# A change to a kernel

A Trainium2 kernel in raw Bass. Each change is traced through the code before it is run; then its result is given, and at the end why.

## The inputs

From the reference program:

~~~python
D_MODEL = 1024
BATCH = 1
SEQ = 512
DEPTH = 2
N_META = 16
NORM_EPS = 1e-6
SSM_D_INNER = 2 * D_MODEL
SSM_HEAD_DIM = 64
SSM_HEADS = SSM_D_INNER // SSM_HEAD_DIM
SSM_GROUPS = 4
SSM_HEADS_PER_GROUP = SSM_HEADS // SSM_GROUPS
SSM_STATE = 128
SSM_CONV = 4
SSM_CHUNK = 256
SSM_CONV_DIM = SSM_D_INNER + 2 * SSM_GROUPS * SSM_STATE
SSM_IN_DIM = SSM_D_INNER + SSM_CONV_DIM + SSM_HEADS
SB_HEAD_DIM = 64
SB_HEADS = D_MODEL // SB_HEAD_DIM
SB_WIDTH = SB_HEADS * SB_HEAD_DIM
SB_Q_BLOCK = 128
D_FF = 256 * ((8 * D_MODEL // 3 + 255) // 256)
FFN_CONV = 3
HEAD_DIM = 64
FOX_HEADS = 8
RET_HEADS = 8
FOX_WIDTH = FOX_HEADS * HEAD_DIM
RET_WIDTH = RET_HEADS * HEAD_DIM
EVEN_MIX_WIDTH = FOX_WIDTH + RET_WIDTH
FOX_Q_BLOCK = 128
RET_CHUNK = 128
EVEN_SIZES = (FOX_WIDTH, FOX_WIDTH, FOX_WIDTH, FOX_HEADS, RET_WIDTH, RET_WIDTH, RET_WIDTH, EVEN_MIX_WIDTH)
EVEN_IN = sum(EVEN_SIZES)
EVEN_SPLITS = tuple(int(v) for v in np.cumsum(EVEN_SIZES)[:-1])
NSA_HEADS = 16
def setup_inputs(seed=0):
    out = dict(first_inputs(seed))
    for name, value in second_inputs(seed + 1).items():
        if name != "x":
            out[name + "_2"] = value
    return out
def setup_inputs(seed=0):
    import zlib
    import numpy as np
    out = dict(_drawn_inputs(seed))
    spreads = {}
    factors = {'kv_norm': 4.857,
     'sb_norm': 8.0,
     'ffn_norm': 2.926,
     'ffn_conv_b': 2.876,
     'even_b_f_2': 42.352,
     'even_gn_g_2': 2.894,
     'odd_norm_g_2': 3.478,
     'odd_b_gate_2': 7.019,
     'odd_pe_k_2': 8.0,
     'odd_pe_v_2': 3.523}
    for name, (base, spread) in spreads.items():
        noise = np.random.default_rng([zlib.crc32(name.encode()), seed]).standard_normal(out[name].shape)
        drawn = base * np.exp(spread * noise) if base else spread * noise
        out[name] = jnp.asarray(drawn.astype(out[name].dtype))
    for name, factor in factors.items():
        out[name] = (out[name] * factor).astype(out[name].dtype)
    return out
~~~

## The kernel

This version passes the check below. Parts that the changes do not touch are left out, as marked.

~~~python
from contextlib import ExitStack
import numpy as np
import concourse.bass as bass
from concourse import mybir
F32 = mybir.dt.float32
ACT = mybir.ActivationFunctionType
ALU = mybir.AluOpType
AX = mybir.AxisListType
P = 128
D = 1024
KD = D // P
META = 16
S = 512
L = META + S
LH = L // 2
SKIP = META - 2
L1 = L - SKIP
BANK = 512
# ... lines 19 to 21 left out
GROUPS = 4
# ... lines 23 to 32 left out
RETH = 8
# ... lines 34 to 63 left out
def ssd_order():
    def projections(g):
        return [("B", g, 0), ("C", g, 0)] + [("x", g, j) for j in range(4)]
    def through(g, tiles):
        out = [("carry", g, 0)]
        then = [("z", g + 1, 0), ("bt", g + 1, 0)] if g + 1 < GROUPS else []
# ... lines 70 to 119 left out
STREAM = [("ssd", len(SSD_UNITS)), ("ffn0a", 11), ("down0a", 8), ("ffn0b", 11), ("down0b", 8),
# ... lines 121 to 123 left out
          ("ev_z", 4), ("eout", 4),
          ("od_q", 4), ("od_kc", 1), ("od_vc", 1), ("od_ks", 1), ("od_kw", 1), ("od_vs", 1),
          ("od_vw", 1), ("od_z", 4), ("ck", 2), ("cv", 2), ("oout", 4)]
TILES = [("ssd", len(SSD_M)), ("ffn0a", 22), ("down0a", 8), ("ffn0b", 22), ("down0b", 8),
# ... lines 128 to 130 left out
         ("ev_z", 6), ("eout", 8),
# ... lines 132 to 139 left out
MIX = [(kind, t, part) for t in range(RETH // 2)
# ... lines 141 to 169 left out
def build(nc, x_in, stream, down, params_in, tables_in, out):
    ctx = ExitStack()
    with ctx:
        def sb(name, shape):
            return ctx.enter_context(nc.sbuf_tensor(name, shape, F32))
# ... lines 175 to 182 left out
        def sem(name):
            if name not in sems:
                sems[name] = ctx.enter_context(nc.semaphore(name))
            return sems[name]
# ... lines 187 to 189 left out
        uT, uT_at = sb_at("uT", [P, KD, L])
        sq = sb("sq", [P, 2, L])
# ... lines 192 to 202 left out
        PD = ctx.enter_context(nc.psum_tensor("PD", [P, 2, BANK], F32))
        def prm(name, rows=P):
            at, n = PARAMS[name]
            return par[0:rows, at:at + n]
# ... lines 207 to 223 left out
        round_over("uT", uT_at, 0, KD * L)
# ... lines 225 to 229 left out
        def r32(ap, first=None):
            for at, cols, t in rounded[ap.tensor.name]:
                if at == first or first is None and at <= ap.offset < at + cols:
                    return bass.AP(tensor=t, offset=ap.offset - at if at else ap.offset,
                                   ap=((cols, P),) + tuple(ap.ap)[1:])
        def split(ap, first=None):
            return r32(ap, first).bitcast(F32)
# ... lines 237 to 240 left out
        yh, yl = (arena[:, n * KD * S:(n + 1) * KD * S].rearrange("p (k l) -> p k l", k=KD) for n in range(2))
# ... lines 242 to 265 left out
        PD_flat = PD[:, :, :].rearrange("p a b -> p (a b)")
# ... lines 267 to 333 left out
        def y_high(g):
# ... lines 335 to 347 left out
        def decays(e):
            return ssd["Dm"][:, e % 4, :] if e % 4 < 2 else sq[:, e % 4 - 2, 0:512]
# ... lines 350 to 353 left out
        def sb_z(u, e):
            return [PC[:, e, 0:432], PS[e][:, 0:416], PS[e][:, BANK:2 * BANK]][u % 3]
        def sb_out(j):
            return PD[:, :, :].rearrange("p a b -> p (a b)")[:, 2 * BANK - L:2 * BANK]
        vT = arena[:, sbm["W"].offset:sbm["W"].offset + KD * L].rearrange("p (k l) -> p k l", k=KD)
# ... lines 359 to 367 stand in the diff
            kind, _, part = MIX[n]
            ret = kind == "ret"
            tiles = ([(0, 0)], [(1, 0), (3, 384)], [(2, 0)]) if ret else ([(3, 0)], [(2, 0), (0, 384)], [(1, 0)])
            return [(a, at, S - P * a if ret else P * (a + 1)) for a, at in tiles[part]]
        def mix_x_of(n):
# ... lines 373 to 387 left out
        uT_flat = uT[:, :, :].rearrange("p k l -> p (k l)")
        od_table = uT_flat[:, 0:4 * S].rearrange("p (n e c) -> p n e c", n=2, e=2)
        def od_table_of(t, e):
            return od_table[:, t % 2, e, :] if t else sq[:, e, 0:S]
# ... lines 392 to 402 left out
        uv = uT[:, :, 0:S]
# ... lines 404 to 416 left out
        def _(sp):
            def load_stage(stage, n, first_unit=0):
# ... lines 419 to 422 left out
                def load(it, r, first):
                    if in_run:
                        h = H0[stage] + r
                        slot, ready = raw_slot(h), raw_ready[h % HS]
                        if run_start and first and r < HS:
                            sp.wait_ge(ps_full, M0[stage])
                        elif not first or h >= HS:
                            done, value = rest_done(h - 2)
                            sp.wait_ge(done, value if first else it * R + value)
                    else:
# ... lines 433 to 435 left out
                        if not first:
                            sp.wait_ge(ps_full, it * per + used_up(U0[stage] + r) - per)
                        elif stage == "ck":
                            done, value = rest_done(H0["od_z"] + 2 + r)
                            sp.wait_ge(done, value)
                        elif stage == "cv":
                            sp.wait_ge(ps_full, M0["ck"] + r)
                        elif before in RUN_OF:
                            sp.wait_ge(ps_full, M0[stage])
                        elif n_ >= R:
                            sp.wait_ge(ps_full, used_up(U0[stage] + r - R))
                    sp.dma_start(slot[:, 0:width],
                                 src[bass.ds(it * R + src0 + r, 1), :, :].rearrange("a p n -> (a p) n")
                                 ).then_inc(ready, 16)
                if stage == "ssd":
                    load(0, 1, True)
                    sp.dma_start(par[:, PAR_A:], params_in[:, PAR_A:]).then_inc(sem("loaded_b"), 16)
# ... lines 453 to 456 left out
                if full > 1:
                    with sp.Fori(1, full) as it:
# ... lines 459 to 464 left out
            def stage_start(stage):
                at = names.index(stage)
                return names[at - 1] if at else stage
            sp.dma_start(par[:, 0:PAR_A], params_in[:, 0:PAR_A]).then_inc(loaded, 16)
            sp.dma_start(raw_slot(0), stream[0:1, :, :].rearrange("a p n -> (a p) n")).then_inc(raw_ready[0], 16)
# ... lines 470 to 489 stand in the diff
                            sp.wait_ge(h_upd, H_BASE["even"] + KD)
                        sp.dma_start(ev["decay"].rearrange("p a b -> p (a b)"), tables_in[:, at:at + 2 * S]
                                     ).then_inc(sem("decay_in"), 16)
                if stage == "eout":
                    load_stage("eout", 4, 2)
                if stage == "od_vw":
                    load_stage("od_z", 1)
                    sp.wait_ge(sem("pad2"), 1)
                    for which, (raw, moved) in enumerate((("kc", 1), ("vc", 1), ("ks", 0), ("kw", 0))):
                        sp.wait_ge(sem("odk_full"), 2 * which + 2)
                        for gg in range(NG):
                            src = odr[raw][DH * (gg % 2):DH * (gg % 2) + DH, gg // 2, :]
                            if moved:
                                dst = od["A2"][:, which, gg, :, :].rearrange("p j c -> p (j c)")
                                w = CB + 2
                                sp.dma_start(dst[0:DH, :], src).then_inc(sem("dup"), 16)
                                sp.dma_start(dst[DH:P, 0:15 * w], src[:, w:16 * w]).then_inc(sem("dup"), 16)
                                sp.dma_start(dst[DH:P, 15 * w:15 * w + CB], src[:, 1:1 + CB]).then_inc(sem("dup"), 16)
                            else:
                                dst = od["ksd" if raw == "ks" else "kwd"][:, gg, :]
                                sp.dma_start(dst[0:DH, :], src).then_inc(sem("dup"), 16)
                                sp.dma_start(dst[DH:P, :], src).then_inc(sem("dup"), 16)
                if stage == "od_z":
                    sp.wait_ge(sem("dup"), 16 * 10 * NG)
                    at, n = TABLES["cmp_bias"]
                    sp.dma_start(od["cmp_bias"].rearrange("p a b -> p (a b)"), tables_in[:, at:at + n]
                                 ).then_inc(sem("loaded_b"), 16)
            for k in range(0, KD, 2):
                sp.wait_ge(sem("out_full"), k + 2)
                sp.dma_start(out.rearrange("p (k l) -> p k l", k=KD)[:, k:k + 2, :], uv[:, k:k + 2, :]).then_inc(stored, 16)
            sp.wait_ge(stored, 16 * KD // 2)
        @block.tensor
        def _(pe):
# ... lines 523 to 527 left out
            def stats(name, width, tokens=False):
# ... lines 529 to 532 left out
                busy({"ffn0": 3, "ffn1": 4, "even": 4, "odd": 4}.get(name, 0), PD[:, 0, :])
                pe.wait_ge(sem("total_full"), NORM[name] + 1)
                if name == "even":
                    mm(PC[:, 1, 0:S], ones, sq[:, 1, 0:S], start=True, stop=True)
                for a, b in pieces(width):
                    last = mm(pc[:, v0 + a:v0 + b], ones, sd[:, a:b], start=True, stop=True)
                if tokens:
                    for t, at in enumerate(range(0, width, P)):
                        n = min(P, width - at)
                        last = mm(PD[0:n, 0, t:t + 1], sd[:, at:at + n], ones[:, 0:1], start=True, stop=True)
                last.then_inc(sem("sum_done"), 1)
            def three(out_, a, ah, b, bh, start, stop):
                mm(out_, r32(ah), r32(bh), start=start, stop=False)
                mm(out_, r32(ah), r32(b), start=False, stop=False)
                return mm(out_, r32(a), r32(bh), start=False, stop=stop)
# ... lines 548 to 586 left out
            def sel(g, e):
                h = HPG * g + e
                return pick[0:96, h:h + 1].to_broadcast([96, P])
# ... lines 590 to 594 left out
            def pe_step(what, g, j):
# ... lines 596 to 612 left out
                elif what in ("B", "C", "x", "z"):
# ... lines 614 to 618 left out
                    project("ssd", 0, 1, M, unit, KD, mcol, uT, uh, first).then_inc(ps_full, 1)
                elif what == "s":
# ... lines 621 to 623 left out
                    project("ssd", 0, 1, M, unit, 4, P * (j % 4), x_of(g), y_high(g),
# ... lines 625 to 706 left out
            def ffn_pe(i):
                n = ffn_width(i)
                for half, part in enumerate("ab"):
                    if half == 0:
                        project_units(f"ffn{i}{part}", range(FIRST), uT[:, :, 0:n], uh[:, :, 0:n],
# ... lines 712 to 848 left out
            def late_gate(stage, m):
                if m == 0:
                    unit_ready(stage, 0, 3)
                project(stage, 0, 2 * R, 6 + m, 3, KD, m * P, uv, uhs, tile=PD[:, m, :]).then_inc(sem("late_z"), 1)
# ... lines 853 to 885 left out
            def fox_outputs(n):
# ... lines 887 to 890 left out
                if part == 0 and t:
                    pe.wait_ge(sem("y_raw"), 2 * t - 1)
# ... lines 893 to 912 left out
            def group_mean(t):
                pe.wait_ge(sem("go_full"), t + 1)
                mm(PD[:, 1, :], ev["mean"], ev["go"], start=True, stop=True).then_inc(sem("gm_full"), 1)
            late_gate("ev_z", 0)
            pe.wait_ge(sem("ev_full"), 9)
# ... lines 918 to 923 left out
            pe.wait_ge(sem("zs_full"), 8)
# ... lines 925 to 936 left out
            project_units("eout", 4, yl, yh, (sem("y_full"), [2 * k if k < 4 else 2 * k - 7 for k in range(KD)]))
# ... lines 938 to 963 left out
            def compressed():
# ... lines 965 to 970 left out
                pe.wait_ge(sem("zs_full"), 15)
# ... lines 972 to 1018 left out
            def odd_outputs(n):
# ... lines 1020 to 1022 left out
                if n == 0:
                    pe.wait_ge(sem("od_full"), 5)
                    pe.wait_ge(sem("zs_full"), 16)
# ... lines 1026 to 1058 left out
            project_units("oout", 4, yl, yh, (sem("y_full"), 8))
            stats("last", S)
        @block.scalar
        def _(act):
            A = nc.scalar.activation
            act.wait_ge(loaded, 16)
            def hand_over(name, h, k, high=None):
                width = h.shape[2]
                act.wait_ge(h_upd, H_BASE[name] + k + 1)
                if high is not None:
                    A(r32(high[:, k, 0:width]), h[:, k, :], ACT.Copy, scale=gain_of(name, k)).then_inc(sem("uh_full"), 1)
# ... lines 1070 to 1075 left out
                else:
                    if k >= 2:
                        act.wait_ge(sem("sq_seen"), SQ_BASE[name] + k - 1)
                    A(sq[:, k % 2, 0:width], h[:, k, :], ACT.Square).then_inc(sq_full, 1)
            def deviation(name, width, tokens=False):
# ... lines 1081 to 1094 left out
                if tokens:
                    full = width // P
                    A(rstd_t[:, 0:full], PD[:, 0, 0:full], ACT.Sqrt, bias=bias, scale=1.0 / D)
                    if width % P:
                        n = width % P
                        A(rstd_t[0:n, full:full + 1], PD[0:n, 0, full:full + 1], ACT.Sqrt, bias=bias[0:n], scale=1.0 / D)
                if name == "even":
                    A(sq[:, 1, 0:S], PC[:, 1, 0:S], ACT.Sqrt, bias=prm("eps"), scale=1.0 / D)
                signal(act, sd_full)
            def high_part(stage, it, r):
# ... lines 1105 to 1111 left out
                if real in WEIGHT_GAIN:
                    for k in range(KD):
                        cols = slice(256 * k, 256 * k + 256)
                        last = A(r32(high_slot(h)[:, cols]), raw_slot(h)[:, cols], ACT.Copy,
                                 scale=prm(WEIGHT_GAIN[real])[:, k:k + 1])
                    last.then_inc(sem("high_full"), 1)
                else:
                    A(r32(high_slot(h)[:, 0:width]), raw_slot(h)[:, 0:width], ACT.Copy).then_inc(sem("high_full"), 1)
# ... lines 1120 to 1124 left out
            def high_piece(h, n):
# ... lines 1126 to 1128 left out
                last = A(r32(high_slot(h)[:, cut]), raw_slot(h)[:, cut], ACT.Copy)
                if n == PIECES - 1:
                    last.then_inc(sem("high_full"), 1)
            def watch(stage, n_tiles, per_unit, each=None):
                for r in range(n_tiles // per_unit):
                    tile_wait(act, stage, 0, n_tiles, (r + 1) * per_unit - 1)
                    high_next(stage, 0, r)
                    if each:
                        for j in range(r * per_unit, (r + 1) * per_unit):
                            each(j)
            high_part("ssd", 0, 0)
            for k in range(KD):
                if k % 2 == 0:
                    act.wait_ge(sem(f"x_in{k // 2}"), 16)
                A(r32(uh[:, k, :]), hT[:, k, :], ACT.Copy, scale=prm("ssd_norm")[:, k:k + 1]).then_inc(sem("uh0_full"), 1)
                if k >= 2:
                    act.wait_ge(sem("sum_seen"), k - 1)
                A(sq[:, k % 2, :], hT[:, k, :], ACT.Square).then_inc(sem("square_full"), 1)
            high_part("ssd", 0, 1)
            def act_step(what, g, j):
# ... lines 1149 to 1185 left out
                elif what == "bt":
                    act.wait_ge(ps_full, M + 1)
                    A(ssd["Btok"][0:META, 0, :], t[0:META, BANK:BANK + P], ACT.Copy)
                    A(ssd["Btok"][:, 1:5, :].rearrange("p a b -> p (a b)"), t[:, 0:BANK], ACT.Copy)
# ... lines 1190 to 1204 left out
                elif what == "pair":
# ... lines 1206 to 1208 left out
                    A(r32(y_high(g)[:, j, :], 0), x, ACT.Copy, scale=prm("gate_norm")[:, 4 * g + j:4 * g + j + 1]
# ... lines 1210 to 1220 left out
            def ffn_act(i):
# ... lines 1222 to 1224 left out
                for half, part in enumerate("ab"):
                    stage = f"ffn{i}{part}"
                    n0 = DK * (2 * i + half)
                    for r in range(DK):
                        for m, raw in ((0, "rawg"), (1, "rawv")):
                            if raw_tile(i, half, r, m) >= 0:
                                tile_wait(act, stage, 0, 2 * R, 2 * r + m)
                                A(ffn[raw][:, FCONV - 1:FCONV - 1 + n],
                                  tile_of(stage, 2 * r + m)[:, first_column(n):first_column(n) + n], ACT.Copy)
# ... lines 1234 to 1238 left out
                        if half == 0 and r < 2:
                            for k in range(4 * r, 4 * r + 4):
                                act.wait_ge(sem("n_raw"), 8 * i + k + 1)
                                A(r32(uh2[:, k, 0:n], NORMED), sq[:, k % 2, 0:n], ACT.Copy).then_inc(sem("nh_full"), 1)
# ... lines 1243 to 1252 left out
            for t, at in enumerate(range(0, L, P)):
                n = min(P, L - at)
                tile_wait(act, "vt", 0, 2, t)
                A(sbm["v"][0:n, t, :], tile_of("vt", t)[0:n, :], ACT.Copy).then_inc(free_of("vt", t), 1)
# ... lines 1257 to 1272 left out
            def sb_high(j):
                act.wait_ge(sem("o_full"), j + 1)
                A(r32(oh[:, j, :], 0), sb_out(j), ACT.Copy).then_inc(sem("oT_high"), 1)
# ... lines 1276 to 1301 left out
            def silu_z(stage, z, base, n=8):
                for j in range(n):
                    act.wait_ge(sem("zs_full"), base + j + 1)
# ... lines 1305 to 1307 left out
            def late_silu(z, base, j):
                act.wait_ge(sem("zs_full"), base + j + 1)
                A(z[:, j, :], z[:, j, :], ACT.Silu)
            silu_z("ev_z", ev["z"], 0, 6)
# ... lines 1312 to 1323 left out
                        signal(act, sem("fx_e"))
            def fox_copy(n):
                f = mix_before(n)[0]
                used = sum(w for _, _, w in mix_parts(n))
                act.wait_ge(sem("fx_t"), 2 * f + 2)
# ... lines 1329 to 1335 stand in the diff
            nc.scalar.preload_act_table_set("natural_log_exp_and_others")
            mix_ahead(2)
            for n in range(len(MIX) + 4):
                t = n // 6
                if n < len(MIX) and MIX[n][0] == "fox":
# ... lines 1341 to 1343 left out
                if n % 6 == 4 and n < len(MIX):
                    act.wait_ge(sem("gd_full"), t + 1)
                    A(ev["go"], ev["gd"], ACT.Square).then_inc(sem("go_full"), 1)
                if n % 6 == 5:
                    act.wait_ge(sem("gm_full"), t + 1)
                    A(ev["go"], PD[:, 1, :], ACT.Ln, bias=prm("gn_eps")).then_inc(sem("gl_full"), 1)
                    act.wait_ge(sem("gl_full"), t + 1)
                    A(ev["go"], ev["go"], ACT.Exp, scale=-0.5).then_inc(sem("gr_full"), 1)
# ... lines 1352 to 1368 left out
            for which, stage in enumerate(("ck", "cv")):
                for hid in range(2):
                    tile_wait(act, stage, 0, 2, hid)
                    t = tile_of(stage, hid)
                    A(od["hb"][:, 2 * which + hid:2 * which + hid + 1], t[:, CB:CW], ACT.Copy)
# ... lines 1374 to 1378 left out
                    else:
                        A(od["h1v"][:, hid, 0, :, :], t[:, 0:CB].unsqueeze(1).to_broadcast([P, 4, CB]), ACT.Silu, bias=b_)
                        for g in range(1, NG):
                            A(od["h1v"][:, hid, g, :, :], t[:, CW * g:CW * g + CB].unsqueeze(1).to_broadcast([P, 4, CB]),
# ... lines 1383 to 1386 left out
            A(od["kcmp"], PC[:, 0, 0:P], ACT.Copy)
# ... lines 1388 to 1401 left out
            def odd_copy(n):
# ... lines 1403 to 1406 left out
                A(od["PT"][:, f % 2, 1, :], PC[:, 1, :], ACT.Copy).then_inc(sem("ns_c1"), 1)
# ... lines 1408 to 1413 left out
            for i in range(4):
                rows = slice(CB * i, CB * (i + 1))
                A(od["Vbd"][rows, :, i * DH:(i + 1) * DH], PD[rows, 0, 0:256].rearrange("p (g d) -> p g d", g=NG), ACT.Copy)
# ... lines 1417 to 1419 left out
            for n in range(len(ODD) + 3):
# ... lines 1421 to 1424 left out
                if n >= 3 and ODD[n - 3][0] == "pair" and ODD[n - 3][2] == 4:
                    t = ODD[n - 3][1]
                    act.wait_ge(sem("ny_raw"), t + 1)
                    A(r32(yh[:, t, :], 0), sq[:, t % 2, 0:S], ACT.Copy).then_inc(sem("ny_high"), 1)
# ... lines 1429 to 1433 left out
        def _(dve):
# ... lines 1435 to 1438 left out
            def take_over(name, h, k, low=None, high=None):
                width = h.shape[2]
                if low is not None:
                    dve.wait_ge(sem("uh_full"), HI_BASE[name] + k + 1)
                    V.scalar_tensor_tensor(r32(low[:, k, 0:width]), h[:, k, :], gain_of(name, k),
                                           split(high[:, k, 0:width]), ALU.mult, ALU.subtract).then_inc(u_full, 1)
                acc, squared = sd[:, 0:width], sq[:, k % 2, 0:width]
                if name == "ffn0":
                    return
                if name == "even":
                    for n, (acc, eps) in enumerate(((sd[:, 0:S], 0.0), (sq[:, 1, 0:S], 0.0))):
                        dve.wait_ge(sq_full, SQ_BASE[name] + 2 * k + n + 1)
                        if k == 0:
                            V.tensor_copy(acc, sq[:, 0, 0:S])
                        else:
                            V.tensor_tensor(acc, acc, sq[:, 0, 0:S], ALU.add)
                        signal(dve, sem("sq_seen"))
                else:
                    dve.wait_ge(sq_full, SQ_BASE[name] + k + 1)
                    if k == 1:
                        V.tensor_tensor(acc, sq[:, 0, 0:width], squared, ALU.add)
# ... lines 1460 to 1464 left out
                if k == KD - 1:
                    if name == "even":
                        V.scalar_tensor_tensor(sd[:, 0:S], sq[:, 1, 0:S], EPS, sd[:, 0:S], ALU.mult, ALU.add)
# ... lines 1468 to 1483 left out
            def scaled(stage, n, dst, width, scale=None, done=None, each=None, then=None, at=0):
                v0 = first_column(width)
                for j in range(n):
                    tile_wait(dve, stage, 0, 2, j)
                    t = tile_of(stage, j)[:, v0:v0 + width]
                    if scale is None:
                        V.tensor_tensor(dst[:, j, 0:width], t, rstd[:, 0:width], ALU.mult).then_inc(free_of(stage, j), 1)
                    else:
                        V.scalar_tensor_tensor(dst[:, j, 0:width], t, scale, rstd[:, at:at + width], ALU.mult, ALU.mult
                                               ).then_inc(free_of(stage, j), 1)
                    if each:
                        signal(dve, each)
                    if then:
                        then(j)
                if done:
                    signal(dve, done)
# ... lines 1500 to 1502 left out
            V.tensor_tensor(w_dt, w_dt, prm("ssd_norm").unsqueeze(2).to_broadcast([P, KD, 32]), ALU.mult
                            ).then_inc(sem("wdt_full"), 1)
            for k in range(KD):
# ... lines 1506 to 1508 left out
                V.scalar_tensor_tensor(r32(uT[:, k, :]), hT[:, k, :], prm("ssd_norm")[:, k:k + 1], split(uh[:, k, :]),
                                       ALU.mult, ALU.subtract).then_inc(sem("u0_full"), 1)
                dve.wait_ge(sem("square_full"), k + 1)
                if k == 1:
                    V.tensor_tensor(sd[:, :], sq[:, 0, :], sq[:, 1, :], ALU.add)
                    dve.drain()
                    dve.sem_inc(sem("sum_seen"), 2)
                elif k > 1:
                    V.tensor_tensor(sd[:, :], sd[:, :], sq[:, k % 2, :], ALU.add)
# ... lines 1518 to 1522 left out
            def of_heads(a, n, c, g):
                return a[0:n, c, g * HPG:(g + 1) * HPG].unsqueeze(2).to_broadcast([n, HPG, DH])
            def three_parts():
# ... lines 1526 to 1534 left out
                V.tensor_tensor(left[rows[0], :], acs_keep, acs_parts[rows[0], :].bitcast(F32), ALU.subtract)
# ... lines 1536 to 1542 left out
                V.tensor_tensor(acs_parts[rows[2], :], left[rows[2], :], acs_parts[rows[2], :].bitcast(F32), ALU.subtract)
                signal(dve, sem("parts_full"))
            def dve_step(what, g, j):
# ... lines 1546 to 1604 left out
                elif what == "end":
                    dve.wait_ge(ps_full, M + 1)
                    V.tensor_tensor(ssd["w2"][0:META, 0, :], t[0:META, 0:32], ssd["acsT"][0:META, 0, :], ALU.subtract)
                    V.tensor_tensor(ssd["w2"][:, 1:5, :], t[:, 32:160].rearrange("p (a b) -> p a b", a=4),
                                    ssd["acsT"][:, 1:5, :], ALU.subtract).then_inc(sem("wdiff_full"), 1)
# ... lines 1610 to 1615 left out
                elif what == "gram":
# ... lines 1617 to 1620 left out
                    V.tensor_tensor(ssd["Gm"][:, :, :], t[:, 0:BANK].rearrange("p (a b) -> p a b", a=4),
                                    prm("mask_sl").unsqueeze(1).to_broadcast([P, 4, P]), ALU.mult).then_inc(free, 1)
                elif what == "l0":
                    dve.wait_ge(ps_full, M + 1)
                    V.tensor_tensor(L0[0:META, :, :], t[0:META, 0:HPG * META].rearrange("p (h l) -> p h l", h=HPG),
                                    ssd["acsT"][0:META, 0, g * HPG:(g + 1) * HPG].unsqueeze(2).to_broadcast(
                                        [META, HPG, META]), ALU.subtract).then_inc(free, 1)
# ... lines 1628 to 1649 left out
                elif what == "carry" and j == 0:
                    dve.wait_ge(sem("l0_exp"), g + 1)
                    V.tensor_tensor(L0[0:META, :, :], L0[0:META, :, :],
                                    ssd["Gm0"][0:META, :].unsqueeze(1).to_broadcast([META, HPG, META]), ALU.mult
                                    ).then_inc(sem("m0_full"), 1)
                elif what == "decay":
                    dve.wait_ge(sem("pc_full"), HPG * g + j + 1)
                    V.tensor_tensor(decays(j).rearrange("p (c l) -> p c l", c=4), spread_of(j).rearrange("p (c l) -> p c l", c=4),
                                    ssd["acsT"][:, 1:5, g * HPG + j:g * HPG + j + 1].to_broadcast([P, 4, P]), ALU.max
# ... lines 1659 to 1671 left out
                elif what == "low":
                    x = x_of(g)[:, j, :]
                    dve.wait_ge(sem("yh_full"), 4 * g + j + 1)
                    V.scalar_tensor_tensor(r32(x, 0), x, prm("gate_norm")[:, 4 * g + j:4 * g + j + 1], split(y_high(g)[:, j, :], 0),
                                           ALU.mult, ALU.subtract).then_inc(sem("yn_full"), 1)
# ... lines 1677 to 1688 left out
            for step in SSD:
                dve_step(*step)
                if step[0] == "s" and step[1] == GROUPS - 1 and step[2]:
                    take_over("ffn0", hT, step[2] - 1, uT, uh)
            take_over("ffn0", hT, KD - 1, uT, uh)
            gained = [(stage, r) for stage in WEIGHT_GAIN for r in range(4)]
            def gained_rest(n):
# ... lines 1696 to 1698 left out
                for k in range(KD):
                    cut = slice(256 * k, 256 * k + 256)
                    last = V.scalar_tensor_tensor(r32(rest[:, cut]), raw[:, cut], prm(WEIGHT_GAIN[stage])[:, k:k + 1],
                                                  split(top[:, cut]), ALU.mult, ALU.subtract)
# ... lines 1703 to 1718 left out
            def ffn_dve(i):
# ... lines 1720 to 1723 left out
                if i:
# ... lines 1725 to 1727 left out
                    for name, of, m in (("w_f", "even_norm", FOXH), ("w_gate", "odd_norm", 48)):
                        w = prm(name).rearrange("p (k m) -> p k m", k=KD)
                        V.tensor_tensor(w, w, prm(of).unsqueeze(2).to_broadcast([P, KD, m]), ALU.mult
                                        ).then_inc(sem("wf_full"), 1)
                inverse(f"ffn{i}", width)
                def normalised(k):
                    for n in (k, k + 1):
                        V.scalar_tensor_tensor(sq[:, n % 2, 0:width], h[:, n, :], gain_of(f"ffn{i}", n), rstd[:, 0:width],
                                               ALU.mult, ALU.mult).then_inc(sem("n_raw"), 1)
                    for n in (k, k + 1):
                        dve.wait_ge(sem("nh_full"), 8 * i + n + 1)
                        V.tensor_tensor(r32(ul2[:, n, 0:width], NORMED), sq[:, n % 2, 0:width],
                                        split(uh2[:, n, 0:width], NORMED), ALU.subtract
# ... lines 1741 to 1750 left out
                for half, part in enumerate("ab"):
                    stage = f"ffn{i}{part}"
                    n0 = DK * (2 * i + half)
                    for r in range(DK):
# ... lines 1755 to 1777 left out
                        V.tensor_copy(r32(hi, 0), glu)
                        dve.drain()
                        V.tensor_tensor(r32(rest, 0), glu, split(hi, 0), ALU.subtract).then_inc(sem("act_full"), 1)
# ... lines 1781 to 1787 left out
                    elif i == 0:
                        residual(f"down{i}{part}", "sb", hT, uT, uh)
# ... lines 1790 to 1795 left out
            scaled("sbv", 8, vT, L, done=sem("vT_full"), then=lambda j: gained_rest(2 + j // 2) if j % 2 else None)
            scaled("sbk", 8, sbm["kT"], L, done=sem("qkv_full"), then=lambda j: gained_rest(6 + j // 2) if j % 2 else None)
            V.memset(sbm["qT"][:, :, 0:SKIP], 0.0)
            scaled("sbq", 8, sbm["qT"][:, :, SKIP:], L1, DH ** -0.5, sem("qkv_full"),
                   then=lambda j: gained_rest(10 + j // 2) if j in (1, 3) else None, at=SKIP)
# ... lines 1801 to 1803 left out
                    V.tensor_scalar(sbm["A"][:, e, sb_zone(u)], sb_z(u, e), TOP, None, ALU.min).then_inc(sem("z_top"), 1)
# ... lines 1805 to 1807 left out
                    V.tensor_tensor(sbm["SP"][:, e, sb_zone(u)], sb_z(u, e), sbm["A"][:, e, sb_zone(u)], ALU.max
                                    ).then_inc(sem("sp_full2"), 1)
            def sb_low(j):
                dve.wait_ge(sem("oT_high"), j + 1)
                V.tensor_tensor(r32(ol[:, j, :], 0), sb_out(j), split(oh[:, j, :], 0), ALU.subtract
# ... lines 1813 to 1823 left out
            residual("wo", "ffn1", h1, uT, uh)
            ffn_dve(1)
            inverse("even", S, True)
            scaled("ev_qf", 4, ev["q"][:, 0:4, :], S, DH ** -0.5, sem("ev_full"))
            scaled("ev_kf", 4, ev["k"][:, 0:4, :], S, done=sem("ev_full"))
# ... lines 1829 to 1843 left out
            V.tensor_tensor(fl, fl, fv, ALU.subtract)
            dve.drain()
            V.tensor_tensor_scan(ev["negc"][0:FOXH, :], fone, fl, 0.0, ALU.mult, ALU.add)
            signal(dve, sem("negc_full"))
            evacuate_v("ev_vf", 2, ev["vf"], done=sem("ev_full"))
            scaled("ev_qr", 4, ev["q"][:, 4:8, :], S, done=sem("ev_full"))
            scaled("ev_kr", 4, ev["k"][:, 4:8, :], S, done=sem("ev_full"))
            evacuate_v("ev_vr", 2, ev["vr"])
            dve.drain()
# ... lines 1853 to 1859 stand in the diff
                                       ALU.mult, ALU.add).then_inc(sem("ev_full"), 1)
            def residual_stream(k):
                if k < 4:
# ... lines 1863 to 1869 stand in the diff
                signal(dve, sem("zs_full"))
            def mix_x(n):
                kind, t, part = MIX[n]
                f, r = mix_before(n)
                dve.wait_ge(sem("mix_s"), f + r + 1)
                if kind == "ret":
                    if part == 0:
                        dve.wait_ge(sem("decay_in"), 16 * (t + 1))
                    for i, at, w in mix_parts(n):
                        last = V.tensor_tensor(mix_x_of(n)[:, :, at:at + w],
                                               PS[n % 2].rearrange("p (e c) -> p e c", e=2)[:, :, at:at + w],
                                               ev["decay"][:, :, 0:w], ALU.mult)
# ... lines 1882 to 1888 stand in the diff
                        V.tensor_tensor_reduce(out=mix_x_of(n)[:, e, at:at + w], in0=mix_s(n, e)[:, at:at + w],
                                               in1=mix_sums_of(2 * t + e)[:, 0:w], scale=-1.0, scalar=3e38, op0=ALU.add,
                                               op1=ALU.min, accum_out=ev["nm"][:, f % 4, c:c + 1])
                signal(dve, sem("fx_x"))
            def mix_invert(n):
# ... lines 1894 to 1898 left out
                V.reciprocal(r, r).then_inc(sem("fx_r"), 1)
            def fox_copy(n):
                f = mix_before(n)[0]
                used = sum(w for _, _, w in mix_parts(n))
                dve.wait_ge(sem("fx_t"), 2 * f + 1)
# ... lines 1904 to 1920 stand in the diff
                    fox_copy(n)
                if n % 6 == 4 and n < len(MIX):
                    dve.wait_ge(sem("ro_full"), t + 1)
                    V.tensor_copy(ev["gd"], PD[:, 1, :]).then_inc(sem("gd_full"), 1)
# ... lines 1925 to 1938 stand in the diff
                    mix_low(2 * t - 2, t - 1)
                if n >= 6 and n % 6 == 3:
                    mix_low(2 * t - 1, 3 + t)
            residual("eout", "odd", h2, uv, uhs)
            inverse("odd", S, True)
# ... lines 1944 to 1946 left out
            scaled("od_q", 8, od["q"], S, DH ** -0.5, sem("od_full"))
# ... lines 1948 to 1952 left out
            for x in ("kc", "vc", "ks", "kw"):
# ... lines 1954 to 1960 left out
                else:
                    scaled(f"od_{x}", 2, odr[x], S)
# ... lines 1963 to 1966 left out
            def positions():
                dve.wait_ge(sem("dup"), 16 * 10 * NG)
                for which, pe_ in enumerate(("pe_k", "pe_v")):
                    for o in range(2):
                        last = V.tensor_copy(od["A2"][:, which, :, 0:16:2, CB + o],
                                             prm(pe_)[:, 8 * o:8 * o + 8].unsqueeze(1).to_broadcast([P, NG, 8]))
                last.then_inc(sem("pe_in"), 1)
            scaled("od_z", 6, od["z"], S, each=sem("zs_full"),
                   then=lambda j: positions() if j == 4 else None)
            def odd_x(n):
# ... lines 1977 to 1984 left out
                if kind == "blocks":
# ... lines 1986 to 1995 left out
                    V.tensor_tensor(X3, X3, od["mxc"].unsqueeze(2).to_broadcast([P, 16, CB]), ALU.subtract
# ... lines 1997 to 2033 left out
            for n in range(len(ODD) + 4):
# ... lines 2035 to 2046 left out
                if n >= 2 and n - 2 < len(ODD) and ODD[n - 2][0] == "pair" and ODD[n - 2][2] == 4:
                    t = ODD[n - 2][1]
                    dve.wait_ge(sem("no_full"), t + 1)
                    V.tensor_tensor(sq[:, t % 2, 0:S], PD[:, t % 2, :], od["z"][:, t, :], ALU.mult).then_inc(sem("ny_raw"), 1)
                if n >= 4 and n - 4 < len(ODD) and ODD[n - 4][0] == "pair" and ODD[n - 4][2] == 4:
                    t = ODD[n - 4][1]
                    dve.wait_ge(sem("ny_high"), t + 1)
                    V.tensor_tensor(r32(yl[:, t, :], 0), sq[:, t % 2, 0:S], split(yh[:, t, :], 0), ALU.subtract
# ... lines 2055 to 2061 left out
        def _(pool):
            G = nc.gpsimd
            pool.wait_ge(loaded, 16)
            def rest(h, width):
                low, raw, high = (slot(h) for slot in (rest_slot, raw_slot, high_slot))
                for a in range(0, width, width // PIECES):
                    cut = slice(a, a + width // PIECES)
                    last = G.tensor_tensor(r32(low[:, cut]), raw[:, cut], split(high[:, cut]), ALU.subtract)
                last.then_inc(sem("rest_full"), 1)
            def piece(h, n):
# ... lines 2072 to 2075 left out
                last = G.tensor_tensor(r32(low[:, cut]), raw[:, cut], split(high[:, cut]), ALU.subtract)
# ... lines 2077 to 2099 left out
            def square_sum(k):
                pool.wait_ge(sq_full, SQ_BASE["ffn0"] + k + 1)
                if k == 1:
                    G.tensor_tensor(sd[:, :], sq[:, 0, :], sq[:, 1, :], ALU.add)
                    pool.drain()
                    pool.sem_inc(sem("sq_seen"), 2)
                elif k > 1:
                    G.tensor_tensor(sd[:, :], sd[:, :], sq[:, k % 2, :], ALU.add)
# ... lines 2108 to 2165 left out
            G.tensor_tensor(od["cg"], od["gates"].rearrange("p (h b) a -> p h b a", b=3)[:, :, 0, :],
                            prm("cmp_seen").rearrange("p (a c) -> p a c", a=4)[:, :, 0].unsqueeze(1).to_broadcast([P, NH, 4]),
# ... lines 2168 to 2175 left out
            for n, (kind, t, u) in enumerate(ODD):
                f, c = odd_before(n)
                if kind == "blocks":
# ... lines 2179 to 2182 left out
                    G.tensor_tensor(od_x[:, n % 4, 1, :].rearrange("p (a i c) -> p i a c", a=4, i=4),
                                    od_x[:, n % 4, 0, :].rearrange("p (i a c) -> p i a c", i=4, a=4),
                                    od["cfc"].rearrange("p (i a) -> p i a", i=4).unsqueeze(3).to_broadcast([P, 4, 4, CB]),
# ... lines 2186 to 2228 left out
    ev = i["even_w_in_2"][0]
# ... lines 2230 to 2318 left out
~~~

## The check

Each version is built for the chip and then run in the instruction-level simulator with its race detector on. The run must end, and the outputs must be finite and agree with the reference within bounds. A version can fail by a data race, a semaphore race, a deadlock, NaN or inf, wrong values, a read of memory that it has not written, or a refusal by the build. The simulator fills memory that was never written with NaN and refuses most reads of bytes that still belong to an earlier tile.

## Change 1, to the kernel above

~~~diff
--- before.py
+++ after.py
@@ -359,9 +359,11 @@
         ev = carve([("q", 8, S), ("k", 8, S), ("vf", 4, S), ("vr", 4, S), ("z", 8, S), ("negc", S),
                     ("decay", 2, S), ("go", S), ("gd", S), ("mean", P), ("nm", 4, 4), ("rs", 4, 4), ("X", 4, 2, S),
                     ("PT", 2, 2, S)])
-        mix_sums = uT[:, :, :].rearrange("p k l -> p (k l)")[:, 0:8 * S].rearrange("p (h c) -> p h c", h=8)
+        mix_sums = uT[:, :, :].rearrange("p k l -> p (k l)")[:, 0:4 * S].rearrange("p (h c) -> p h c", h=4)
         def mix_sums_of(h):
-            return (ev["go"], ev["gd"])[h] if h < 2 else mix_sums[:, h, :]
+            if h < 2:
+                return (ev["go"], ev["gd"])[h]
+            return sq[:, h - 2, 0:S] if h < 4 else mix_sums[:, h - 4, :]
         def mix_before(n):
             return tuple(sum(kind == of for kind, _, _ in MIX[:n]) for of in ("fox", "ret"))
         def mix_parts(n):
@@ -470,20 +472,27 @@
             for k in range(0, KD, 2):
                 sp.dma_start(hT[:, k:k + 2, :].rearrange("p k l -> p (k l)"), x_in[:, k * L:(k + 2) * L]
                              ).then_inc(sem(f"x_in{k // 2}"), 16)
+            def spread_sums(h):
+                row = ev["negc"][h:h + 1, :]
+                sp.dma_start(mix_sums_of(h), row.unsqueeze(1).to_broadcast([1, P, S])
+                             ).then_inc(sem(f"negc_in{h // 2 % 2}"), 16)
             for stage, n in STREAM:
                 load_stage(stage, 2 if stage == "eout" else n, 1 if stage in ("ssd", "od_z") else 0)
                 if stage in ("ev_z", "eout"):
                     for t in range(0, 1) if stage == "ev_z" else range(1, 4):
                         at = TABLES["decay"][0] + 2 * S * t
-                        if t:
+                        if t == 0:
+                            sp.wait_ge(sem("negc_full"), 1)
+                            for h in range(3):
+                                spread_sums(h)
+                        elif t < 3:
+                            if t == 1:
+                                sp.wait_ge(sem("zs_full"), 6)
+                                spread_sums(3)
                             sp.wait_ge(sem("late_z"), 2)
                             sp.wait_ge(sem("fx_x"), 3 * t - 2)
-                        else:
-                            sp.wait_ge(sem("negc_full"), 1)
-                        for h in (2 * t, 2 * t + 1):
-                            row = ev["negc"][h:h + 1, :]
-                            sp.dma_start(mix_sums_of(h), row.unsqueeze(1).to_broadcast([1, P, S])
-                                         ).then_inc(sem("negc_in"), 16)
+                            for h in (2 * t + 2, 2 * t + 3):
+                                spread_sums(h)
                         if t:
                             sp.wait_ge(sem("rt_x"), 3 * t)
                         else:
@@ -1329,7 +1338,7 @@
                 A(ev["PT"][:, f % 2, 1, 0:used], PC[:, 1, 0:used], ACT.Copy).then_inc(sem("fx_c1"), 1)
             def mix_high(c, k):
                 act.wait_ge(sem("y_raw"), c + 1)
-                A(r32(yh[:, k, :], 0), sq[:, c % 2, 0:S], ACT.Copy).then_inc(sem("y_high"), 1)
+                A(r32(yh[:, k, :], 0), ev["z"][:, k, :], ACT.Copy).then_inc(sem("y_high"), 1)
             mix_ahead(0)
             late_silu(ev["z"], 0, 7)
             signal(act, sem("z_full2"))
@@ -1853,7 +1862,7 @@
             V.reciprocal(sq[:, 1, 0:S], sq[:, 1, 0:S])
             def centred(t):
                 v3 = ev["vr"][:, t, :].rearrange("p (h d) -> p h d", h=RETH)
-                total = sq[:, 0, RETH * t:RETH * (t + 1)]
+                total = sq[:, t // 2, S + RETH * (t % 2):S + RETH * (t % 2 + 1)]
                 V.tensor_reduce(total, v3, AX.X, ALU.add)
                 dve.drain()
                 V.scalar_tensor_tensor(v3, total.unsqueeze(2).to_broadcast([P, RETH, DH]), -1.0 / DH, v3,
@@ -1863,7 +1872,12 @@
                     centred(k)
                 V.scalar_tensor_tensor(h2[:, k, :], h2[:, k, :], prm("final_norm")[:, k:k + 1], sq[:, 1, 0:S],
                                        ALU.mult, ALU.mult)
-            scaled("ev_z", 6, ev["z"], S, each=sem("zs_full"), then=residual_stream)
+            def residual_streams(j):
+                for k in ((0,), (1, 2), (3,), (4, 5), (6, 7), ())[j]:
+                    residual_stream(k)
+                if j == 4:
+                    dve.drain()
+            scaled("ev_z", 6, ev["z"], S, each=sem("zs_full"), then=residual_streams)
             def late_z(z, of, m):
                 dve.wait_ge(sem("late_z"), of + m + 1)
                 V.tensor_tensor(z[:, 6 + m, :], PD[:, m, :], rstd[:, 0:S], ALU.mult)
@@ -1882,7 +1896,7 @@
                     last.then_inc(sem("rt_x"), 1)
                     return
                 if part == 0:
-                    dve.wait_ge(sem("negc_in"), 32 * (t + 1))
+                    dve.wait_ge(sem(f"negc_in{t % 2}"), 32 * (t // 2 + 1))
                 for e in range(2):
                     for m, (a, at, w) in enumerate(mix_parts(n)):
                         c = 2 * e + m
@@ -1904,17 +1918,14 @@
                 V.tensor_copy(ev["PT"][:, f % 2, 0, 0:used], PC[:, 0, 0:used]).then_inc(sem("fx_c0"), 1)
             def mix_low(c, k):
                 dve.wait_ge(sem("y_high"), c + 1)
-                V.tensor_tensor(r32(yl[:, k, :], 0), sq[:, c % 2, 0:S], split(yh[:, k, :], 0), ALU.subtract
+                V.tensor_tensor(r32(yl[:, k, :], 0), ev["z"][:, k, :], split(yh[:, k, :], 0), ALU.subtract
                                 ).then_inc(sem("y_full"), 1)
             late_z(ev["z"], 0, 0)
-            residual_stream(6)
             for n in range(2):
                 mix_x(n)
             mix_invert(0)
             late_z(ev["z"], 0, 1)
             mix_x(2)
-            residual_stream(7)
-            dve.drain()
             for n in range(len(MIX) + 4):
                 t = n // 6
                 if n < len(MIX) and MIX[n][0] == "fox":
@@ -1925,14 +1936,15 @@
                 if n >= 6 and n % 6 == 1:
                     dve.wait_ge(sem("z_full2"), 1)
                     dve.wait_ge(sem("fo_full"), t)
-                    V.tensor_tensor(sq[:, 0, 0:S], PD[:, 0, :], ev["z"][:, t - 1, :], ALU.mult).then_inc(sem("y_raw"), 1)
+                    V.tensor_tensor(ev["z"][:, t - 1, :], PD[:, 0, :], ev["z"][:, t - 1, :], ALU.mult
+                                    ).then_inc(sem("y_raw"), 1)
                 if n + 3 < len(MIX):
                     mix_x(n + 3)
                 mix_invert(n + 2)
                 if n >= 6 and n % 6 == 1:
                     dve.wait_ge(sem("gr_full"), t)
-                    y = sq[:, 1, 0:S]
-                    V.scalar_tensor_tensor(y, ev["gd"], prm("gn_g")[:, t - 1:t], ev["z"][:, 3 + t, :], ALU.mult, ALU.mult)
+                    y = ev["z"][:, 3 + t, :]
+                    V.scalar_tensor_tensor(y, ev["gd"], prm("gn_g")[:, t - 1:t], y, ALU.mult, ALU.mult)
                     dve.drain()
                     V.tensor_tensor(y, y, ev["go"], ALU.mult).then_inc(sem("y_raw"), 1)
                 if n >= 6 and n % 6 == 2:
~~~

### Trace

1. Hunks in order.
- `mix_sums_of`: rows 0,1 stay in `go`/`gd`, rows 2,3 move to `sq[:, 0..1, 0:S]`, rows 4..7 to the first 4·S columns of `uT`.
- sp: new `spread_sums(h)`, semaphore `negc_in` split into `negc_in0`/`negc_in1`. Rows 0..2 are sent at t=0, row 3 and rows 4,5 at t=1, rows 6,7 at t=2, none at t=3.
- ACT `mix_high`: source `sq[:, c % 2]` becomes `ev["z"][:, k]`.
- DVE `centred`: `total` moves to `sq[:, t//2, S+8(t%2) : ...]`.
- DVE `residual_streams`: all eight residual scalings run inside the `ev_z` evacuation, with a drain at j=4. The two late calls and the late drain go.
- `mix_x` waits the parity semaphore. `mix_low` reads `ev["z"]`, and the two `y_raw` producers work in place in it.

2. Shapes. `sq` is [P, 2, L] with L = 528 and S = 512. `centred` t=0 uses sq[0] columns 512..519, t=1 520..527, t=2 and t=3 the same in sq[1]. The end is 528 = L, so it is in bounds, and disjoint from 0..511 where rows 2,3 go. `mix_sums` takes 4·512 = 2048 of 8·528 = 4224 columns; h−4 is 0..3. The index tuple in `residual_streams` has six entries for j = 0..5, and names each k of 0..7 once.

3. Does row 2, written by DMA into sq[:, 0, 0:S] after only `sp.wait_ge(sem("negc_full"), 1)`, meet a live reader? The earlier users of sq[0] are the "even" squares: ACT writes, DVE adds after `sq_full` waits, and all of that precedes the scan in DVE's program. The scan is followed by `signal(dve, sem("negc_full"))`. After that, the printed DVE code touches `sq[:, 1, 0:S]` (reciprocal and residual reads) and the `total` columns. The old `total` at sq[0] columns 0..31 would have collided, and that is exactly what the new address avoids. `evacuate_v` and the body of `signal` are left out; nothing printed puts sq[0] in their use.

4. Does row 3, written into sq[:, 1, 0:S], overtake the residual scalings that read that row? sp has `sp.wait_ge(sem("zs_full"), 6)` before `spread_sums(3)`. In `scaled`, each j runs: the op, `signal(dve, each)`, then `then(j)`.
- j=0: zs_full 1, then k=0.
- j=1: 2, then k=1,2.
- j=2: 3, then k=3.
- j=3: 4, then k=4,5.
- j=4: 5, then k=6,7, then `dve.drain()`.
- j=5: the op, then zs_full 6, with nothing after it.

So the sixth increment follows the drain, which follows the last read of sq[1]. A wait for 5 would have been early; 6 is right. No later `residual_stream` call remains. The ACT Sqrt write and the PE read of sq[1] lie before DVE's reciprocal, through the norm chain.

5. Can a wait on the split semaphore be met by the wrong increments? The parity is h//2%2: rows 0,1,4,5 count on in0, rows 2,3,6,7 on in1.
- Pair 0 waits in0 ≥ 32. Rows 4,5 are issued only after `fx_x` ≥ 1, which the first fox `mix_x` signals after it passed that wait.
- Pair 1 waits in1 ≥ 32: rows 2 and 3 are both needed, 16 each. Rows 6,7 come after fx_x ≥ 3·2−2 = 4, signalled by pair 1's first part.
- Pair 2 waits in0 ≥ 64, met by rows 0,1,4,5 only.
- Pair 3 waits in1 ≥ 64, met by rows 2,3,6,7.

Two DMAs sharing one count are each awaited as a full total, which the Trainium skill's page "DMA: Bandwidth & Descriptors" demands, since partial counts tell nothing of which bytes landed. No mixing arises.

6. Could sp and DVE wait on each other? At t=1 sp waits zs_full 6, late_z 2, fx_x 1, rt_x 3. Pair 0 needs only in0 ≥ 32 and the decay of t=0, both issued at t=0. Rows 2,3 precede the late_z wait, so pair 1 gets them no later than before. At t=2 sp needs fx_x 4, which needs in1 = 32, already sent. Rows 4,5 for pair 2 were sent at t=1. At t=3 only `rt_x` ≥ 9 remains for the single decay buffer, whose readers that count covers. No cycle appears.

7. Rows 4..7 overwrite `uT`, which `late_gate` reads as `uv`. `sp.wait_ge(sem("late_z"), 2)` stands before rows 4,5 at t=1 and is passed again at t=2. The late_z increments ride on the projecting matmuls, and the Trainium skill's TensorE page says matmuls complete in program order, so all reads of `uv` have ended. The later write of `uv` by the `eout` residual is on DVE, behind the DVE reads and a `dve.drain()`.

8. Is the removed drain missed? It stood between `mix_x(2)` and the loop and covered the h2 updates and the reads of sq[1] before `y = sq[:, 1, 0:S]`. The y target is no longer sq, and the h2 updates are now drained at j=4. Moving k=6,7 earlier needs only `h2` and the reciprocal of sq[1], which is written before the `scaled("ev_z", ...)` call, with a scaled op and a signal between. `ev_full` still gets its four increments from `centred`, only sooner.

9. The in-place z. At n=7 (t=1), DVE waits `z_full2` and `fo_full`, then z[0] = PD[:, 0]·z[0], y_raw 1. Then z[4] = gd·gn_g·z[4], drain, z[4]·go, y_raw 2. At n=25 (t=4): z[3] and z[7], y_raw 7 and 8. `z_full2` is signalled after `late_silu(ev["z"], 0, 7)`, so ACT has finished writing every z tile. The operand count is legal: one PSUM input, one SBUF input, output at the input's own address with equal pattern.

10. Do consumers name the same tile? `mix_low(2 * t - 2, t - 1)` reads z[t−1], the fox tile; `mix_low(2 * t - 1, 3 + t)` reads z[3+t], the retention tile. `mix_high` takes the same (c, k) signature and writes yh[:, k]; its call lines are left out, but k already had to name the yh tile that `mix_low` splits. ACT waits y_raw ≥ c+1, DVE waits y_high ≥ c+1. Each z tile is written once as y, so no reuse hazard like the old two-slot sq exists.

11. Does anything overwrite ev z between y and `mix_low`? yh/yl are arena columns 0..16·S; in `carve` z stands behind q 8, k 8, vf 4, vr 4, so at 24·S from its start, and wherever carve starts at or after zero that clears them. The odd stage's buffers could reuse z; the printed ones are filled after `residual("eout", ...)`, which needs y_full. Any early fills of odd-stage pads would stand in lines left out, and cannot be judged.

12. sq rows 2,3 are read by DVE in pair 1 only (2t+e = 2,3). The next writer of sq is the "odd" hand-over, gated by `h_upd` from a DVE instruction after all mixing. Ordered.

13. Weighing. No fault was met. The riskiest new access is the DMA of row 3 into sq[:, 1, 0:S], closed by `sp.wait_ge(sem("zs_full"), 6)` behind the drain at j=4. The residual doubt is a longer life of `ev["z"]` against any unseen early odd-stage fills, which would be a race. The forecast is a pass.

Verdict before the run: it passes the check (chance of passing: 83 in 100).

### Result

The version passed the check. It also gave the right result on a Trainium2 chip.

## Why change 1 passed

A near version failed with a data race:

~~~text
RaceCondition: Single-core race (core 0)
WRITE(sq) without proper synchronization with prior op READ(sq) which is DVE instruction #1282, but this WRITE is only synchronized with DVE instructions through #1276. The current op is SDMA packets on HWDGE queue of SP (qSPDynamicHW) engines 0,1,2,3,4,5,6,7,8,9,10,11,12,13,14,15 (#144 on engine 0).
[cut]
~~~

From that version to this one:

~~~diff
--- before.py
+++ after.py
@@ -484,7 +484,10 @@
                         if t == 0:
                             sp.wait_ge(sem("negc_full"), 1)
-                            for h in range(4):
+                            for h in range(3):
                                 spread_sums(h)
                         elif t < 3:
+                            if t == 1:
+                                sp.wait_ge(sem("zs_full"), 6)
+                                spread_sums(3)
                             sp.wait_ge(sem("late_z"), 2)
                             sp.wait_ge(sem("fx_x"), 3 * t - 2)
@@ -1860,5 +1863,5 @@
             def centred(t):
                 v3 = ev["vr"][:, t, :].rearrange("p (h d) -> p h d", h=RETH)
-                total = sq[:, 0, RETH * t:RETH * (t + 1)]
+                total = sq[:, t // 2, S + RETH * (t % 2):S + RETH * (t % 2 + 1)]
                 V.tensor_reduce(total, v3, AX.X, ALU.add)
                 dve.drain()
@@ -1870,5 +1873,10 @@
                 V.scalar_tensor_tensor(h2[:, k, :], h2[:, k, :], prm("final_norm")[:, k:k + 1], sq[:, 1, 0:S],
                                        ALU.mult, ALU.mult)
-            scaled("ev_z", 6, ev["z"], S, each=sem("zs_full"), then=residual_stream)
+            def residual_streams(j):
+                for k in ((0,), (1, 2), (3,), (4, 5), (6, 7), ())[j]:
+                    residual_stream(k)
+                if j == 4:
+                    dve.drain()
+            scaled("ev_z", 6, ev["z"], S, each=sem("zs_full"), then=residual_streams)
             def late_z(z, of, m):
                 dve.wait_ge(sem("late_z"), of + m + 1)
@@ -1914,5 +1922,4 @@
                                 ).then_inc(sem("y_full"), 1)
             late_z(ev["z"], 0, 0)
-            residual_stream(6)
             for n in range(2):
                 mix_x(n)
@@ -1920,6 +1927,4 @@
             late_z(ev["z"], 0, 1)
             mix_x(2)
-            residual_stream(7)
-            dve.drain()
             for n in range(len(MIX) + 4):
                 t = n // 6
~~~

The easiest break was a table row sent by DMA into `sq` while DVE still read it. In the near version `for h in range(4)` ran after only `negc_full`. Row 2 landed in `sq[:, 0, 0:S]`, where `total = sq[:, 0, RETH * t:RETH * (t + 1)]` was still in use, and row 3 in `sq[:, 1, 0:S]`, the reciprocal that `residual_stream` reads, up to k=7 after `mix_x(2)`. The message reports a WRITE(sq) by an SP-queue DMA against a DVE read, #1282, ordered only through #1276. It does not name the half.

This version removes both conflicts. `total` moves to columns 512 to 527, beyond a row's 0 to 511. Row 3 waits for `sp.wait_ge(sem("zs_full"), 6)`: all eight scalings are done by j=4, which ends in `dve.drain()`, and only j=5 raises the sixth count. Dropping the late k=6 and k=7 calls is part of that, since the wait could not cover them.

The deciding rule comes from the code and the message: a DMA write over bytes that an engine other than its issuer reads needs a wait that covers the last of those reads. With only one of the two repairs: not run. The earlier kernel sent rows 2 and 3 into `uT`, so these reads of `sq` met no DMA there.

The trace in hindsight. The forecast was right. Step 4 decided it, counting which k each j scales and showing that 5 would be too early; step 3 saw that the old `total` columns would have collided with row 2. One phrase in step 10 is false: "Each z tile is written once as y". Tiles 4 to 7 are written twice, by `scalar_tensor_tensor` and then `tensor_tensor`, with `y_raw` raised only on the second, so the order holds. Steps 3, 10 and 11 rested partly on left-out lines: `evacuate_v` and `signal`, the `mix_high` call, `carve` and any early odd-stage fills. The simulator reported no race on `ev["z"]`, and the chip's result was right, though one right result does not exclude a race there.

To carry over. When a DMA target moves into a scratch buffer, list every remaining read of that buffer, small statistics included, and count whether the DMA's wait can be met only after the last of them.
